# A change to a kernel

A Trainium2 kernel in raw Bass. Each change is traced through the code before it is run; then its result is given, and at the end why.

## The inputs

From the reference program:

~~~python
D_MODEL = 1024
BATCH = 1
SEQ = 256
DEPTH = 1
N_MEM = 256
D_MIX = D_MODEL
DN_HEADS = 4
DN_HEAD_DIM = 128
DN_WIDTH = DN_HEADS * DN_HEAD_DIM
CONV_WIDTH = 4
CHUNK = 64
S5_WIDTH = D_MIX - DN_WIDTH
S5_CH_PER_GROUP = 16
S5_GROUPS = S5_WIDTH // S5_CH_PER_GROUP
S5_STATE = 64
X_HEADS = 4
X_HEAD_DIM = D_MODEL // X_HEADS
D_FF = -(-8 * D_MODEL // (3 * 256)) * 256
EPS = 1e-6
OFF_Q = 0
OFF_K = OFF_Q + DN_WIDTH
OFF_V = OFF_K + DN_WIDTH
OFF_Z = OFF_V + DN_WIDTH
OFF_A = OFF_Z + DN_WIDTH
OFF_B = OFF_A + DN_HEADS
OFF_U = OFF_B + DN_HEADS
D_IN = OFF_U + S5_WIDTH
DEPTH_2 = 2
HEAD_DIM = 64
N_HEADS = D_MODEL // HEAD_DIM
N_SB_HEADS = N_HEADS // 2
N_MOBA_HEADS = N_HEADS - N_SB_HEADS
N_FOX_HEADS = N_HEADS
Q_BLOCK = 128
MOBA_BLOCK = 256
MOBA_TOPK = 3
ROPE_THETA = 10000.0
MEM_LEN = 256
XA_HEADS = 4
XA_HEAD_DIM = 64
XA_DIM = XA_HEADS * XA_HEAD_DIM
D_FF_2 = 2816
CONV_WIDTH_2 = 3
RMS_EPS = 1e-6
NEG_INF = -1e9
N_EVEN = (DEPTH_2 + 1) // 2
N_ODD = DEPTH_2 // 2
def setup_inputs(seed=0):
    out = dict(first_inputs(seed))
    for name, value in second_inputs(seed + 1).items():
        if name != "x":
            out[name + "_2"] = value
    return out
def setup_inputs(seed=0):
    import zlib
    import numpy as np
    out = dict(_drawn_inputs(seed))
    spreads = {}
    factors = {'norm_mix_g': 3.097,
     'dn_norm_g': 4.849,
     's5_a_re': 8.0,
     's5_a_im': 3.014,
     's5_b_re': 4.348,
     's5_b_im': 4.272,
     's5_c_re': 4.276,
     's5_c_im': 4.274,
     's5_log_dt': 3.15,
     's5_b_glu': 8.0,
     'norm_x_g': 8.0,
     'norm_mem_g': 8.0,
     'norm_ffn_g': 3.123,
     'norm_mix_g_2': 3.486,
     'norm_xa_g_2': 8.0,
     'norm_mem_g_2': 8.0,
     'norm_ffn_g_2': 2.951,
     'ffn_conv_b_2': 2.914,
     'final_norm_g_2': 2.791}
    for name, (base, spread) in spreads.items():
        noise = np.random.default_rng([zlib.crc32(name.encode()), seed]).standard_normal(out[name].shape)
        drawn = base * np.exp(spread * noise) if base else spread * noise
        out[name] = __import__('jax').numpy.asarray(drawn.astype(out[name].dtype))
    for name, factor in factors.items():
        out[name] = (out[name] * factor).astype(out[name].dtype)
    return out
~~~

## The kernel

This version passes the check below. Parts that the changes do not touch are left out, as marked.

~~~python
import itertools
from contextlib import ExitStack
import numpy as np
import concourse.bass as bass
from concourse import mybir
P = 128
T = 256
D = 1024
KD = D // P
TT = T // P
F32, F32R, BF16, I32 = mybir.dt.float32, mybir.dt.float32r, mybir.dt.bfloat16, mybir.dt.int32
ACT = mybir.ActivationFunctionType
# ... lines 13 to 15 left out
NF = 22
# ... lines 17 to 49 left out
SLOT = {x: s for s, x in enumerate(in_turn())}
ROW_OF = [ROW[name] + j for name, j in SLOT]
FIRST = {name: SLOT[name, 0] for name in ROW}
SHAPE = {name: (k, m) for name, _, k, m in LINEARS}
KIND = {name: kind for name, kind, _, _ in LINEARS}
STEPS = [(name, j) for name in ("w_in", "m_k1", "m_v1", "m_k0", "m_v0", "x_v", "x_k")
         for j in range(SHAPE[name][0] * SHAPE[name][1] // 8)]
ARG_AT = {4 + 3 * n: n for n in range(8)}
IN_AT = {5 + 3 * n: n for n in range(8)}
# ... lines 59 to 76 stand in the diff
ROPE_Q_AT = {2 * p + 1: p for p in range(4, 8)}
ROPE_K_AT = {2 * p + 2: p for p in range(4, 8)}
# ... lines 79 to 145 left out
    def inc(self, label, *events, by=1):
        sem = self.sem(label)
        self.counts[label] += by
        for e in events:
            assert e not in self.events, e
            self.events[e] = (label, self.counts[label])
        return sem, by
    def at(self, event):
        if self.known is None:
            return self.sem("first_pass"), 1
        label, value = self.known[event]
        return self.sem(label), value
# ... lines 158 to 168 left out
def build(nc, io, known):
    with ExitStack() as ctx:
        sig = Signals(nc, ctx, known)
        inc, at, last = sig.inc, sig.at, sig.last
# ... lines 173 to 188 left out
        R, MR1, MR2 = (sb(n, [P, T])[:] for n in ("rstd", "mem_rstd1", "mem_rstd2"))
        RC = sb("rstd_cols", [P, 3, TT])
        SQ = sb("squares", [P, 2, T])
        SMALL = sb("small", [P, 512])
        ONES_D = sb("ones_d", [P, P])
        MEM_SQ = sb("mem_squares", [P, 2, T])
# ... lines 195 to 197 left out
        bank = [PS[:, i, :] for i in range(8)]
# ... lines 199 to 207 left out
        def par(name, i=0, rows=slice(0, P), n=1):
            return PARS[rows, PAR[name] + i:PAR[name] + i + n]
# ... lines 210 to 214 left out
        eps_c, one_c, half_pi_c = con("eps", 1), con("one", 1), con("half_pi", 1)
# ... lines 216 to 236 left out
        CAX = area(8192, 16, 32)
# ... lines 238 to 241 left out
        ABBT = V1F[:, 0:1024].rearrange("p (a b c) -> p a b c", a=2, b=4)
        CARE, NCARE = (V1F[:, 1024 + 512 * i:1536 + 512 * i].rearrange("p (a b) -> p a b", a=16) for i in range(2))
        NCAIM = area(15360, 16, 32)
        LAG0 = area(15872, 4, 32)
# ... lines 246 to 249 left out
        BBT = area(17920, 2, 4, P)
# ... lines 251 to 264 left out
        GATE = sb("gates", [P, 2, T])
# ... lines 266 to 318 left out
        def _(pe):
# ... lines 320 to 408 left out
            def s5_turn():
# ... lines 410 to 416 left out
                ins.then_inc(*inc("s5_pe", "s5_turned"))
            def s5_lag0():
                pe.wait_ge(*at("s5_cneg"))
                for c, to in ((0, CRE), (1, CIM)):
                    for t in range(16):
                        q = 32 * (t % 4)
                        ins = mm(bank[5][q:q + 32, 32 * (t // 4):32 * (t // 4) + 32], BB[c][:, t, :], to[:, t, :],
                                 start=c == 0 and t < 4, stop=c == 1, tile_position=(0, q), skip_group_check=True)
                ins.then_inc(*inc("s5_pe", "s5_lag0_ps"))
            def s5_in(n):
                if n:
                    pe.wait_ge(*at(("s5_v", n - 1)))
                pe.wait_ge(*at("s5_bbt"))
                pe.wait_ge(*at(("u", n // 2)))
                for c in range(2):
                    for half, w in enumerate((ABBT, BBT)):
# ... lines 433 to 437 left out
                ins.then_inc(*inc("s5_pe", ("s5_bu", n)))
            def s5_out(g):
# ... lines 440 to 446 stand in the diff
                for t, q, _, _ in tiles:
                    mm(even[q:q + 32, :], LAG0[q:q + 32, g, :], U[q:q + 32, g, 0:P], start=True, stop=False,
                       tile_position=(q, q), skip_group_check=True)
                for i, (c, ca) in enumerate(((CRE, CARE), (NCRE, NCARE), (CIM, NCAIM), (CIM, NCAIM))):
# ... lines 451 to 504 left out
            def delta_y(l):
                pe.wait_ge(*at(("bk", min(l, 4))))
                if l:
                    pe.wait_ge(*at(("x", l)))
                b = take(("y", l))
                for n in range(8):
                    if l < 5:
                        for q, r in enumerate(BAND):
                            ins = mm(b[r, 32 * n:32 * n + 32], DTC[l % 3][r, n, :],
                                     XC[r, n, :] if l else con("ident32", 32, rows=r), start=True, stop=True,
                                     tile_position=(32 * q, 32 * q), skip_group_check=True)
                    elif l == 5:
                        for q in (0, 2):
                            ins = mm(b[BAND[q + 1], 32 * n:32 * n + 32], LT[BAND[q], n, 32 * q + 32:32 * q + 64],
                                     XC[BAND[q], n, :], start=True, stop=True, tile_position=(32 * q, 32 * q + 32),
                                     skip_group_check=True)
                    else:
                        ins = mm(b[64:128, 64 * n:64 * n + 64], LT[0:64, n, 64:128], X64[0:64, n, :], start=True,
                                 stop=True, tile_position=(0, 64), skip_group_check=True)
                ins.then_inc(*inc("delta_pe", ("y", l)))
# ... lines 525 to 583 left out
            def delta_on(i):
                pe.wait_ge(*at(("o_sq", i)))
                b = take(("on", i))
                mm(b[:, 0:T], con("ones_h", P), SQ[:, i % 2, :], start=True, stop=True).then_inc(
                    *inc("delta_pe", ("on", i)))
            def delta_vt():
                for half in range(2):
                    b = take(("vt", half))
# ... lines 592 to 594 left out
                    ins.then_inc(*inc("delta_pe", ("vt", half)))
                b = take("kt")
                for h in range(4):
                    ins = tp(b[:, h * P:(h + 1) * P], QKV[:, 4 + h, 0:P], ident)
                ins.then_inc(*inc("delta_pe", "kt"))
            for s, (name, j) in enumerate(STEPS):
# ... lines 601 to 607 stand in the diff
                                 stop=True, skip_group_check=True)
                    ins.then_inc(*inc("sums_done", ("sum", "mem2", KD - 1), ("sum", "mem1", KD - 1)))
                if s in OUT_AT:
                    s5_out(OUT_AT[s])
                middle = None
# ... lines 613 to 618 stand in the diff
                if s == KS_AT:
                    delta_ks()
                if s == VN1_AT:
                    delta_vn(1)
                if s == O1_AT:
                    delta_o1()
                for i in ON_AT.get(s, ()):
                    delta_on(i)
                if KIND[name] == "fm":
                    fm(name, j, x, lambda k: ("whole", ready, k), ahead_of={4: middle} if middle else ())
# ... lines 629 to 637 left out
                if s == 4:
                    s5_lag0()
                if s - 1 in L2_AT:
                    delta_l2(L2_AT[s - 1])
                if s == GATES_AT:
                    delta_gates()
                if s == BETA_AT:
# ... lines 645 to 662 stand in the diff
                    if name in ("m_o0", "m_o1") and m >= 2:
                        mean_square("f1" if name == "m_o0" else "f2", m - 2)
            residual("w_out", B, lambda k: ("mix_lo", "mix", k))
            HALF = (slice(0, 64), slice(64, 128))
# ... lines 667 to 929 left out
        def _(act):
            do = nc.scalar.activation
            done = [FIRST["x_v"]]
            def ahead(s):
                while done[0] <= min(s + SPLIT_SLOTS - 1, SLOTS - 1):
                    n = done[0]
                    act.wait_ge(*at(("w_raw", n)))
                    if not whole(n - SPLIT_SLOTS):
                        act.wait_ge(*at(("slot", n - SPLIT_SLOTS)))
                    do(WHI[:, n % SPLIT_SLOTS, :], RAW[:, n % RAW_SLOTS, :], ACT.Copy).then_inc(
                        *inc("w_hi_made", ("w_hi", n)))
                    done[0] += 1
# ... lines 942 to 945 left out
            def square(tag, m, src, ready, scale=1.0):
# ... lines 947 to 951 left out
                do(dst, src, ACT.Square, scale=scale).then_inc(*inc("squares", ("sq", tag, m)))
            def hi(tag, m, x, src, ready, after=None, key="a_hi"):
# ... lines 954 to 956 left out
                do(x[0][:, m, :], src, ACT.Copy).then_inc(*inc("input_hi", (key, tag, m)))
            def hi_gained(tag, m, x, src, g, ready):
                act.wait_ge(*at(ready))
                do(x[0][:, m, :], src, ACT.Copy, scale=par(g, m)).then_inc(*inc("input_hi", ("a_hi", tag, m)))
            def rstd(tag, dst, src=None, scale=1.0, rows=slice(0, P)):
                act.wait_ge(*at(("sum", tag, KD - 1)))
                do(dst, bank[2][:, 0:T] if src is None else src, ACT.Ln, bias=eps_c).then_inc(*inc("rstd", ("r_ln", tag)))
                act.wait_ge(*at(("r_ln", tag)))
                do(dst, dst, ACT.Exp, scale=-0.5).then_inc(*inc("rstd", ("r", tag)))
# ... lines 966 to 968 left out
            def s5_trig():
                act.wait_ge(*at("s5_turns"))
                do(SMALL[:, 96:112], SMALL[:, 80:96], ACT.Abs).then_inc(*inc("s5_act", "s5_abs"))
# ... lines 972 to 974 left out
                do(SMALL[:, 128:144], SMALL[:, 96:112], ACT.Sin, scale=-SIN_2PI, bias=par("half_pi")).then_inc(
# ... lines 976 to 978 left out
            do(SMALL[:, 0:16], par("log_dt", n=16), ACT.Exp).then_inc(*inc("s5_act", "s5_dt"))
            do(SMALL[0:4, 504:505], par("a_log", rows=slice(0, 4)), ACT.Exp).then_inc(*inc("s5_act", "exp_a_log"))
# ... lines 981 to 987 left out
            silu_set()
            act.wait_ge(*at("c_re"))
# ... lines 990 to 995 stand in the diff
            def s5_tables(n):
                er_, ei_ = TABLES[n % 2]
# ... lines 998 to 1000 left out
                do(ei_, TR, ACT.Sin, scale=SIN_2PI).then_inc(*inc("s5_act", ("s5_ei", n)))
                do(er_, TR, ACT.Abs).then_inc(*inc("s5_act", ("s5_eabs", n)))
                act.wait_ge(*at(("s5_eabs", n)))
                do(er_, er_, ACT.Sin, scale=-SIN_2PI, bias=half_pi_c).then_inc(*inc("s5_act", ("s5_e", n)))
            def conv_first(c):
                act.wait_ge(*at(("xs", c)))
                do(QKV[:, c, :], XS[:, c % 2, :], ACT.Copy, scale=par("conv_w", 36 + c)).then_inc(
# ... lines 1008 to 1011 left out
            def tok_out(name, nh, dst, i, tts=range(TT)):
                w = min(SHAPE[name][1], 4) * P
                for tt in tts:
                    act.wait_ge(*at((name, nh, tt)))
                    do(dst[:, tt, nh * w:(nh + 1) * w], acc((name, nh, tt))[:, 0:w], ACT.Copy,
                       scale=RC[:, i, tt:tt + 1]).then_inc(
                        *inc("tok_out", (name, "out", nh, tt), ("acc", (name, nh, tt))))
            turn = delta_banks(bank)
            def delta_l2_squares(i):
# ... lines 1021 to 1024 left out
                do(XS, QKV[:, 2 * i:2 * i + 2, :], ACT.Square).then_inc(*inc("delta_act", ("qk_sq", i)))
            def delta_l2_norm(i):
# ... lines 1027 to 1029 left out
                do(RN, turn[("l2", i)][0].rearrange("p (a b) -> p a b", a=2), ACT.Ln, bias=eps_c, scale=-1.0).then_inc(
                    *inc("delta_act", ("free", ("l2", i))))
                act.wait_ge(*last("delta_act"))
# ... lines 1033 to 1044 stand in the diff
                    act.wait_ge(*at(("dt_arg", half)))
                    do(DT[:, 4 * half:4 * half + 4, :], DT[:, 4 * half:4 * half + 4, :], ACT.Exp).then_inc(
                        *inc("delta_act", ("dt_exp", half)))
                    b = turn[("gb", half)][0].rearrange("p (a b) -> p a b", a=2)
                    do(E1[:, 2 * half:2 * half + 2, :], b[:, :, P:T], ACT.Exp).then_inc(
                        *inc("delta_act", ("free", ("gb", half))))
                act.wait_ge(*at("col_args"))
                do(SMALL[:, 436:444], SMALL[:, 436:444], ACT.Exp).then_inc(*inc("delta_act", "col_exps"))
            def delta_ys(l):
# ... lines 1054 to 1059 left out
                ins.then_inc(*inc("delta_act", ("ys", l), ("free", ("y", l))))
            def delta_s1():
                act.wait_ge(*at("s1"))
                do(S1, turn["s1"][0].rearrange("p (a b) -> p a b", a=4), ACT.Copy).then_inc(
                    *inc("delta_act", "s1s", ("free", "s1")))
            def delta_ot(c):
# ... lines 1066 to 1068 left out
                do(OT[:, :, c * P:(c + 1) * P], turn[("o", c)][0].rearrange("p (a b) -> p a b", a=4),
                   ACT.Copy).then_inc(*inc("delta_act", ("ot", c), ("free", ("o", c))))
            def delta_o_sq(i):
                if i >= 2:
                    act.wait_ge(*at(("on", i - 2)))
                act.wait_ge(*at(("ot", 1)))
                do(SQ[:, i % 2, :], OT[:, i, :], ACT.Square).then_inc(*inc("delta_act", ("o_sq", i)))
            def delta_on(i):
                act.wait_ge(*at(("on", i)))
                if i >= 2:
                    act.wait_ge(*at(("o_n", i - 2)))
                do(ORN[:, i % 2, :], turn[("on", i)][0][:, 0:T], ACT.Ln, bias=eps_c).then_inc(
                    *inc("delta_act", ("free", ("on", i))))
                act.wait_ge(*last("delta_act"))
                do(ORN[:, i % 2, :], ORN[:, i % 2, :], ACT.Exp, scale=-0.5).then_inc(*inc("delta_act", ("orn", i)))
            def delta_rhs():
                for half in range(2):
                    b = turn[("vt", half)][0]
                    act.wait_ge(*at(("vt", half)))
                    act.wait_ge(*at("cols_out"))
                    for i in range(4):
                        h, c = 2 * half + i // 2, i % 2
                        ins = do(RHS[:, 2 * h + c, :], b[:, i * P:(i + 1) * P], ACT.Copy,
                                 scale=SMALL[:, 420 + 8 * c + 4 + h:420 + 8 * c + 5 + h])
                    ins.then_inc(*inc("delta_act", ("rhs", half), ("free", ("vt", half))))
                act.wait_ge(*at("kt"))
                for h in range(4):
                    ins = do(KDEC[:, h, :], turn["kt"][0][:, h * P:(h + 1) * P], ACT.Copy,
                             scale=SMALL[:, 436 + h:437 + h])
                ins.then_inc(*inc("delta_act", "kdec", ("free", "kt")))
            def gained(tag, m, dst, src, g):
                act.wait_ge(*at(tag[0:4]))
                do(dst[:, m, :], src[:, m, :], ACT.Copy, scale=par(g, m)).then_inc(
                    *inc("mem_gained", ("whole", tag, m)))
            for s, (name, j) in enumerate(STEPS):
                if s in LEVEL_AT:
                    delta_ys(LEVEL_AT[s])
                if s == KS_AT:
                    delta_ot(0)
                if s == O1_AT:
                    delta_ot(1)
                    for i in range(2):
                        delta_o_sq(i)
                    ln_exp()
# ... lines 1113 to 1121 stand in the diff
                if 5 <= s < 17:
                    conv_first(s - 5)
                if 7 <= s < 19:
# ... lines 1125 to 1130 stand in the diff
                    m = MEM_SUMS_AT[s]
                    square("mem2", m, MEM2[:, m, :], "mem2")
                    square("mem1", m, MEM1[:, m, :], "mem1")
                if s in MEM2B_AT:
# ... lines 1135 to 1141 stand in the diff
                    silu_set()
                for m in MEM1_AT.get(s, ()):
                    act.wait_ge(*at("mem1"))
                    act.wait_ge(*at(("slot", FIRST["m_v1"] + 1)))
                    do(BH[:, m, :], MEM1[:, m, :], ACT.Copy, scale=par("g_mem", m)).then_inc(
# ... lines 1147 to 1150 left out
                if s == 26:
                    act.wait_ge(*at("ab"))
# ... lines 1153 to 1159 stand in the diff
                if s in L2_AT:
                    delta_l2_squares(L2_AT[s])
                if name in ("m_v0", "m_v1") and j == 1:
                    act.wait_ge(*at(("rc", "mem2")))
                    tok_out(name, 0, VM[:, int(name[3]), :, :], 2)
                if name == "x_v" and j % 4 == 3:
                    act.wait_ge(*at(("rc", "mem1")))
# ... lines 1167 to 1173 stand in the diff
                    do(YS, YS, ACT.Gelu_apprx_tanh).then_inc(*inc("delta_act", "gelu"))
                if 40 <= s < 44:
                    m = s - 40
                    hi("glu", m, A, YS[:, m, :], "gelu", after=("slot", FIRST["m_v0"] + 1), key="glu_hi")
            def glu_out(m):
                ahead(FIRST["glu"] + m // 2)
# ... lines 1180 to 1185 stand in the diff
                glu_out(m)
            for m in range(4):
                hi("mix", 4 + m, B, YS[:, m, :], ("y_g", m), key="mix_hi")
            def residual(name, tag, g):
                K, M = SHAPE[name]
                for m in range(KD):
                    ahead(FIRST[name] + (m * K + K - 1) // 8)
                    hi_gained(tag, m, A, H[:, m, :], g, ("h", tag, m))
                    square(tag, m, H[:, m, :], ("h", tag, m))
                ahead(FIRST[name] + K * M // 8)
# ... lines 1196 to 1206 left out
            def values_hi(tag, p, src, n=1):
                act.wait_ge(*at(("o", tag, p)))
                do(BH[:, p * n:(p + 1) * n, :], src, ACT.Copy).then_inc(*inc("values_hi", ("o_hi", tag, p)))
# ... lines 1210 to 1217 left out
            def x_turned(h):
# ... lines 1219 to 1221 left out
                do(XPROBT[:, h % 2, :, :], bank[2 + h].rearrange("p (a b) -> p a b", a=2), ACT.Copy).then_inc(
# ... lines 1223 to 1232 left out
            def pair_turned(tag, p):
# ... lines 1234 to 1237 left out
                do(turned[p], PS[:, b:b + 2, 0:384], ACT.Copy).then_inc(*inc("probs_turned", ("pt", tag, p)))
# ... lines 1239 to 1243 left out
            def memory_turned(tag, h):
                act.wait_ge(*at(("tp", tag, h)))
                do(MPROBT[h // 2][:, h % 2, :, :], bank[2 + h].rearrange("p (a b) -> p a b", a=2), ACT.Copy).then_inc(
# ... lines 1247 to 1273 left out
            def rope_angles():
                act.wait_ge(*at("rope_arg"))
                do(SIN, RT, ACT.Sin).then_inc(*inc("rope_act", "sin"))
                do(COS, RT, ACT.Abs).then_inc(*inc("rope_act"))
                act.wait_ge(*last("rope_act"))
                do(COS, COS, ACT.Sin, scale=-1.0, bias=half_pi_c).then_inc(*inc("rope_act", "cos"))
            def ffn(name, tag, tag_next, g_next, conv=None):
                silu_set()
                s = FIRST[name]
                for f in range(NF + 1):
                    if f < NF:
                        for g in range(2):
                            ahead(s)
                            s += 1
                            if conv is not None:
# ... lines 1289 to 1291 left out
                                do(FC[:, 2 * (f % 2) + g, :], FS[:, 2 * (f % 3) + g, :], ACT.Identity,
                                   scale=par(f"cw{conv}", 88 + g * NF + f), bias=par(f"cb{conv}", g * NF + f)).then_inc(
# ... lines 1294 to 1323 left out
            do(MR2, MR2, ACT.Exp, scale=-0.5).then_inc(*inc("rstd", "mx0_second"))
            def sb_logs(p):
# ... lines 1326 to 1329 left out
                do(a, PS[:, b:b + 2, 0:384], ACT.Abs).then_inc(*inc("sb_act"))
                act.wait_ge(*last("sb_act"))
                do(a, a, ACT.Exp, scale=-1.0).then_inc(*inc("sb_act"))
                act.wait_ge(*last("sb_act"))
                do(a, a, ACT.Ln, bias=one_c).then_inc(*inc("sb_act", ("sb_ln", p)))
            def sb_weights(p):
                act.wait_ge(*at(("sb_arg", p)))
                do(SBA[p % 2], SBA[p % 2], ACT.Exp).then_inc(*inc("sb_act", ("sb_a", p)))
# ... lines 1338 to 1364 left out
            do(CK[0:96, :], CQ[0:96, :], ACT.Abs).then_inc(*inc("rope_act"))
            act.wait_ge(*last("rope_act"))
            do(CK[0:96, :], CK[0:96, :], ACT.Exp, scale=-1.0).then_inc(*inc("rope_act"))
            act.wait_ge(*last("rope_act"))
            do(CK[0:96, :], CK[0:96, :], ACT.Ln, bias=one_c[0:96, :]).then_inc(*inc("rope_act", "fox_ln"))
# ... lines 1370 to 1389 left out
        def _(dve):
            v = nc.vector
            done = [FIRST["x_v"]]
            def ahead(s):
                while done[0] <= min(s + SPLIT_SLOTS - 1, SLOTS - 1):
                    n = done[0]
                    if not lo_on_pool(n):
                        dve.wait_ge(*at(("w_hi", n)))
                        v.tensor_tensor(WLO[:, n % SPLIT_SLOTS, :], RAW[:, n % RAW_SLOTS, :],
                                        WHI[:, n % SPLIT_SLOTS, :].bitcast(F32), ALU.subtract).then_inc(
                            *inc("w_lo_made", ("w_lo", n)))
                    done[0] += 1
# ... lines 1402 to 1404 left out
            def lo_gained(tag, m, x, src, g):
                dve.wait_ge(*at(("a_hi", tag, m)))
                v.scalar_tensor_tensor(x[1][:, m, :], src, par(g, m), x[0][:, m, :].bitcast(F32),
                                       ALU.mult, ALU.subtract).then_inc(*inc("input_lo", ("a_lo", tag, m)))
            def lo(tag, m, x, src, key=("a_hi", "a_lo")):
                dve.wait_ge(*at((key[0], tag, m)))
                v.tensor_tensor(x[1][:, m, :], src, x[0][:, m, :].bitcast(F32), ALU.subtract).then_inc(
                    *inc("input_lo", (key[1], tag, m)))
            v.memset(ONES_D[:], 1.0 / D).then_inc(*inc("vector_step", "ones"))
# ... lines 1414 to 1419 left out
            v.reciprocal(den, den).then_inc(*inc("vector_step", "s5_den"))
# ... lines 1421 to 1423 left out
            for m in range(KD):
                v.tensor_scalar(XG[:, m, :], H[:, m, :], par("g_mix", m), None, ALU.mult).then_inc(
# ... lines 1426 to 1429 left out
            def s5_inputs():
# ... lines 1431 to 1437 left out
                step(v.tensor_tensor(BBX[1], BRE, wide(ci), ALU.mult), label="s5_vec")
                v.tensor_tensor(BB[0], BB[0], BBX[0], ALU.subtract)
                step(v.tensor_tensor(BB[1], BB[1], BBX[1], ALU.add), "s5_bb", label="s5_vec")
            def s5_inputs_before():
                v.tensor_tensor(ABB[0], BB[0], wide(a_real), ALU.mult)
                v.tensor_tensor(ABX[0], BB[1], wide(a_imag), ALU.mult)
                v.tensor_tensor(ABB[1], BB[1], wide(a_real), ALU.mult)
# ... lines 1445 to 1456 stand in the diff
                v.tensor_tensor(CARE, CRE, wide(a_real), ALU.mult)
                step(v.tensor_tensor(CAX, CIM, wide(a_imag), ALU.mult), label="s5_vec")
# ... lines 1459 to 1468 stand in the diff
                for j in range(2):
                    ins = v.tensor_scalar(TI[:, j, :], even_times, turns[:, 2 * n + j:2 * n + j + 1], ROUND,
                                          ALU.mult, ALU.add)
                step(ins, label="s5_vec")
                step(v.tensor_scalar(TI, TI, ROUND, None, ALU.subtract), label="s5_vec")
                for j in range(2):
                    ins = v.scalar_tensor_tensor(TR[:, j, :], even_times, turns[:, 2 * n + j:2 * n + j + 1],
                                                 TI[:, j, :], ALU.mult, ALU.subtract)
                ins.then_inc(*inc("s5_vec", ("s5_arg", n)))
            def s5_scan(n):
# ... lines 1479 to 1485 left out
                else:
                    dve.wait_ge(*at("s5_lag0_ps"))
# ... lines 1488 to 1492 left out
                step(v.tensor_tensor(vi_, vi_, TI, ALU.subtract), label="s5_vec")
# ... lines 1494 to 1497 left out
                ins.then_inc(*inc("s5_vec", ("s5_z", n)))
            def s5_back(n):
                er_, ei_ = TABLES[n % 2]
                vr_, vi_ = TURNED[n % 2]
                dve.wait_ge(*at(("s5_z", n)))
# ... lines 1503 to 1506 left out
                ins.then_inc(*inc("s5_vec", ("s5_x", n)))
            def s5_y(g):
                dve.wait_ge(*at(("s5_c", g)))
                halves = lambda x: x.rearrange("p (t k) -> p t k", t=2)
                v.scalar_tensor_tensor(YS[:, g, :].rearrange("p (k t) -> p t k", t=2), halves(U[:, g, :]),
                                       par("s5_d", g), halves(bank[2][:, T:2 * T]), ALU.mult, ALU.add).then_inc(*inc("s5_vec", ("s5_y", g)))
# ... lines 1513 to 1522 left out
            def w_in_out(m):
                dve.wait_ge(*at(("w_in", m)))
                t = ("w_in", m)
                if m < 4:
                    dst, ev = U[:, m, :], ("u", m)
                elif m < 16:
                    dst, ev = XS[:, m % 2, :], ("xs", m - 4)
                elif m < 20:
                    dst, ev = Z[:, m - 16, :], ("z", m - 16)
                if 6 <= m < 16:
                    dve.wait_ge(*at(("conv", m - 6)))
                if m < 4:
                    even_odd = lambda x: x.rearrange("p (k t) -> p t k", t=2)
                    v.tensor_tensor(dst.rearrange("p (t k) -> p t k", t=2), even_odd(acc(t)[:, 0:T]), even_odd(R[:]),
                                    ALU.mult).then_inc(*inc("w_in_out", ev, ("acc", t)))
                elif m < 20:
                    v.tensor_tensor(dst, acc(t)[:, 0:T], R[:], ALU.mult).then_inc(*inc("w_in_out", ev, ("acc", t)))
                else:
                    v.tensor_tensor(GATE[0:4, 0, :], acc(t)[0:4, 0:T], R[0:4, :], ALU.mult)
                    v.tensor_tensor(GATE[32:36, 1, :], acc(t)[32:36, 0:T], R[32:36, :], ALU.mult).then_inc(
                        *inc("w_in_out", "ab", ("acc", t)))
# ... lines 1544 to 1547 left out
            def scaled(name, m, dst, r, scale=1.0):
                t = (name, m)
                dve.wait_ge(*at((name, m)))
                v.scalar_tensor_tensor(dst, acc(t)[:, 0:T], scale, r, ALU.mult, ALU.mult).then_inc(
# ... lines 1552 to 1556 left out
                v.scalar_tensor_tensor(QKV[:, 2 * i:2 * i + 2, :], QKV[:, 2 * i:2 * i + 2, :],
                                       P ** -0.5 if i < 2 else 1.0, RN, ALU.mult, ALU.mult).then_inc(
                    *inc("delta_vec", ("qk_n", i)))
# ... lines 1560 to 1566 stand in the diff
                step(v.tensor_tensor(GATE[0:4, 0, :], GATE[0:4, 0, :], sp_, ALU.add))
                step(v.tensor_scalar(sp_, GATE[0:4, 0, :], SMALL[0:4, 504:505], -1.0, ALU.mult, ALU.mult))
# ... lines 1569 to 1575 stand in the diff
                    dve.wait_ge(*at(name))
                    step(v.tensor_copy(COL.rearrange("p (c x) -> p c x", c=2)[:, :, 4 * i:4 * i + 4],
                                       turn[name][0][:, 0:8].rearrange("p (c x) -> p c x", c=2)),
                         ("free", name), *(["cols_out"] if i else []))
                for half in range(2):
                    dve.wait_ge(*at(("gb", half)))
                    for i in range(4):
                        h, c = 2 * half + i // 2, i % 2
                        ins = v.tensor_scalar(DT[:, 4 * half + i, :],
                                              turn[("gb", half)][0][:, (h % 2) * T + c * P:(h % 2) * T + (c + 1) * P],
                                              COL[:, 8 * c + h:8 * c + h + 1], 0.0, ALU.subtract, ALU.min)
                    g_last = turn[("gb", half)][0].rearrange("p (a b) -> p a b", a=2)[:, :, P - 1]
                    v.tensor_tensor(SMALL[:, 436 + 2 * half:438 + 2 * half], g_last, COL[:, 2 * half:2 * half + 2],
                                    ALU.subtract).then_inc(*inc("delta_vec", ("dt_arg", half)))
# ... lines 1590 to 1624 left out
            def delta_first():
                dve.wait_ge(*at(("bk", 0)))
                v.tensor_tensor(XTC, id32, DTC[0], ALU.subtract).then_inc(*inc("delta_vec", ("xt", 0)))
                dve.wait_ge(*at(("y", 0)))
                v.tensor_tensor(XC, id32, eight(("y", 0)), ALU.subtract).then_inc(
# ... lines 1630 to 1674 left out
            def delta_o_norm(i):
                dve.wait_ge(*at(("orn", i)))
                step(v.scalar_tensor_tensor(OT[:, i, :], OT[:, i, :], par("dn_g"), ORN[:, i % 2, :], ALU.mult,
                                            ALU.mult), ("o_n", i), label="delta_vec")
                v.tensor_tensor(OT[:, i, :], OT[:, i, :], Z[:, i, :], ALU.mult).then_inc(
                    *inc("delta_vec", ("o_n2", i)))
            for s, (name, j) in enumerate(STEPS):
# ... lines 1682 to 1695 left out
                ahead(s)
                for m in MEM1_AT.get(s, ()):
                    dve.wait_ge(*at(("a_hi", "mem1", m)))
                    v.scalar_tensor_tensor(BL[:, m, :], MEM1[:, m, :], par("g_mem", m), BH[:, m, :].bitcast(F32),
                                           ALU.mult, ALU.subtract).then_inc(*inc("input_lo", ("whole", "mem1", m)))
# ... lines 1701 to 1703 left out
                    s5_arg(ARG_AT[s])
                if s in SCAN_AT:
# ... lines 1706 to 1717 stand in the diff
                if s == 1:
                    s5_inputs_before()
                if name in ("m_k0", "m_k1"):
                    l = int(name[3])
# ... lines 1722 to 1728 stand in the diff
                    s5_y(Y_AT[s])
                if s - 1 in L2_AT:
                    delta_norm(L2_AT[s - 1])
                if s == GATES_AT - 1:
                    delta_gate_rows()
                if s == GATES_AT:
                    delta_cols()
                if s == GATES_AT + 1:
                    delta_decays()
                if s == KK_AT:
# ... lines 1739 to 1741 left out
                        couple(l)
                if s == Y0_AT:
# ... lines 1744 to 1749 stand in the diff
                v.tensor_tensor(YS[:, m, :], YS[:, m, :], SG[:, m, :], ALU.mult).then_inc(
                    *inc("delta_vec", ("y_g", m)))
# ... lines 1752 to 1757 left out
            def square_sum(tag, m):
                if m and tag in SUMMED:
# ... lines 1760 to 1762 left out
                    v.tensor_tensor(SS, SS, SQ[:, sq_slot(tag, m), :], ALU.add).then_inc(
# ... lines 1764 to 1777 left out
            def values_lo(tag, p, src, n=1):
                dve.wait_ge(*at(("o_hi", tag, p)))
                s = slice(p * n, (p + 1) * n)
                v.tensor_tensor(BL[:, s, :], src, BH[:, s, :].bitcast(F32), ALU.subtract).then_inc(
# ... lines 1782 to 1784 left out
            def head_max(tag, key, b, o, e):
                dve.wait_ge(*at(("s", tag, key)))
                to = SMALL[:, o + e:o + e + 3].rearrange("p (a b) -> p a b", b=1)[:, 0:3:2, 0]
                v.tensor_reduce(to, b.rearrange("p (a b) -> p a b", a=2), AX.X, ALU.max, negate=True).then_inc(
# ... lines 1789 to 2048 left out
        def _(pool):
# ... lines 2050 to 2100 left out
            def lo_part(n):
                if lo_on_pool(n):
                    pool.wait_ge(*at(("w_hi", n)))
                    g.tensor_tensor(WLO[:, n % SPLIT_SLOTS, :], RAW[:, n % RAW_SLOTS, :],
                                    WHI[:, n % SPLIT_SLOTS, :].bitcast(F32), ALU.subtract).then_inc(
                        *inc("w_lo_pool", ("w_lo", n)))
            for m in range(1, KD):
                for i, tag in enumerate(("mem2", "mem1")):
# ... lines 2109 to 2111 left out
                    g.tensor_tensor(MEM_SQ[:, i, :], MEM_SQ[:, i, :], SQ[:, sq_slot(tag, m), :], ALU.add).then_inc(
# ... lines 2113 to 2116 left out
            for n in range(FIRST["x_v"], SLOTS):
                lo_part(n)
        return sig.events
def delta_banks(bank):
# ... lines 2121 to 2132 stand in the diff
    for i, s in enumerate(steps):
        b = (5, 6, 7)[i % 3] if i < 4 else (6, 7, 3, 4, 5)[(i - 4) % 5]
# ... lines 2135 to 2197 left out
def kernel(**inputs):
# ... lines 2199 to 2201 left out
    w_in = a["w_in"][0]
# ... lines 2203 to 2225 left out
    def put(name, x, rows=P):
# ... lines 2227 to 2273 left out
~~~

## The check

Each version is built for the chip and then run in the instruction-level simulator with its race detector on. The run must end, and the outputs must be finite and agree with the reference within bounds. A version can fail by a data race, a semaphore race, a deadlock, NaN or inf, wrong values, a read of memory that it has not written, or a refusal by the build. The simulator fills memory that was never written with NaN and refuses most reads of bytes that still belong to an earlier tile.

## Change 1, to the kernel above

~~~diff
--- before.py
+++ after.py
@@ -59,18 +59,18 @@
 SCAN_AT = {6 + 3 * n: n for n in range(8)}
 TABLES_AT = {5 + 3 * n: n for n in range(8)}
 BACK_AT = {7 + 3 * n: n for n in range(8)}
-OUT_AT = {11 + 6 * g: g for g in range(4)}
-Y_AT = {12 + 6 * g: g for g in range(4)}
+OUT_AT = {13: 0, 18: 1, 24: 2, 29: 3}
+Y_AT = {14: 0, 19: 1, 25: 2, 30: 3}
 L2_AT = {25 + i: i for i in range(4)}
-GATES_AT, BETA_AT, KK_AT, Y0_AT = 29, 30, 31, 32
-LEVEL_AT = {33 + i: i + 1 for i in range(6)}
-VT_AT = 34
-VN0_AT, KS_AT, VN1_AT, O1_AT = 39, 40, 41, 42
-ON_AT = {43: (0, 1), 44: (2, 3)}
+GATES_AT, BETA_AT, KK_AT, Y0_AT = 29, 30, 31, 33
+LEVEL_AT = {34 + i: i + 1 for i in range(6)}
+VT_AT = 32
+VN0_AT, KS_AT, VN1_AT, O1_AT = 40, 41, 42, 43
+ON_AT = {44: (0, 1)}
 MEM2B_AT = {6 + m: m for m in range(KD)}
 MEM2A_AT = {14 + m: m for m in range(KD)}
 MEM1_AT = {25 + i: range(2 * i, 2 * i + 2) for i in range(4)}
-MEM_SUMS_AT = {6 + m: m for m in range(KD)}
+MEM_SUMS_AT = {11 + m: m for m in range(KD)}
 SB_SCORES_AT = {2 * p + 2: p for p in range(4)}
 SB_CUM_AT = {2 * p + 4: p for p in range(4)}
 SB_VALUES_AT = {2 * p + 5: p for p in range(4)}
@@ -440,7 +440,7 @@
                 if g:
                     pe.wait_ge(*at(("s5_y", g - 1)))
                 pe.wait_ge(*at(("s5_x", 2 * g + 1)))
-                for e in ("s5_ncre", "s5_ncare", "s5_lag0"):
+                for e in ("s5_ncre", "s5_ncare", "s5_ncaim", "s5_lag0"):
                     pe.wait_ge(*at(e))
                 tiles = [(4 * g + i, 32 * i, PRODUCTS[i // 2], i % 2) for i in range(4)]
                 even, odd = (bank[2][:, T + P * i:T + P * (i + 1)] for i in range(2))
@@ -601,7 +601,7 @@
                 x, ready = {"w_in": (XG, "x"), "m_k1": (MEM2B, "mem2b"), "m_v1": (MEM2B, "mem2b"),
                             "m_k0": (MEM2, "mem2a"), "m_v0": (MEM2, "mem2a"), "x_v": (B, "mem1"),
                             "x_k": (B, "mem1")}[name]
-                if s == 15:
+                if s == 20:
                     for i, tag in enumerate(("mem2", "mem1")):
                         pe.wait_ge(*at(("ssq", tag, KD - 1)))
                         ins = mm(bank[5][:, i * T:(i + 1) * T], ONES_D[:], MEM_SQ[:, i, :], start=i == 0,
@@ -613,6 +613,8 @@
                 if s in LEVEL_AT:
                     delta_y(LEVEL_AT[s])
                     middle = lambda: delta_p(LEVEL_AT[s])
+                if s == Y0_AT:
+                    middle = lambda: delta_y(0)
                 if s == VN0_AT:
                     delta_vn(0)
                     middle = delta_s1
@@ -645,18 +647,18 @@
                     delta_betas()
                 if s == KK_AT:
                     delta_kk()
-                if s == 17:
+                if s == 22:
                     rstd_cols("mem2", MR2, bank[6])
                     rstd_cols("mem1", MR1, bank[7])
                 if s in IN_AT:
                     s5_in(IN_AT[s])
-                if s == Y0_AT:
-                    delta_y(0)
                 if s == VT_AT:
                     delta_vt()
             glu = lambda m: fm("glu", m, A, lambda k: ("glu_lo", "glu", k))
             for m in range(4):
                 glu(m)
+                if m < 2:
+                    delta_on(2 + m)
             def residual(name, x, x_ready, ahead_of=()):
                 for m in range(KD):
                     fm(name, m, x, x_ready, ahead_of=ahead_of if m == 0 else ())
@@ -990,6 +992,15 @@
             do(NCRE, CRE, ACT.Copy, scale=-1.0).then_inc(*inc("s5_act", "s5_ncre"))
             act.wait_ge(*at("c_im"))
             do(CIM, CIM, ACT.Copy, scale=-1.0).then_inc(*inc("s5_act", "s5_cneg"))
+            def s5_channel_major():
+                act.wait_ge(*at("s5_turned"))
+                for first, to in ((3, BBT), (6, ABBT)):
+                    for c in range(2):
+                        ins = do(to[:, c, :, :], bank[first + c][:, :].rearrange("p (a b) -> p a b", a=4), ACT.Copy)
+                ins.then_inc(*inc("s5_act", "s5_bbt"))
+            def s5_lag0():
+                act.wait_ge(*at("s5_lag0_ps"))
+                do(LAG0, bank[5][:, 0:P].rearrange("p (a b) -> p a b", a=4), ACT.Copy).then_inc(*inc("s5_act", "s5_lag0"))
             def s5_ncare():
                 act.wait_ge(*at("s5_care"))
                 do(NCARE, CARE, ACT.Copy, scale=-1.0).then_inc(*inc("s5_act", "s5_ncare"))
@@ -1033,12 +1044,12 @@
                 do(RN, RN, ACT.Exp, scale=-0.5).then_inc(*inc("delta_act", ("rn", i)))
             def delta_gate_rows():
                 act.wait_ge(*at("ab"))
-                do(SMALL[0:4, 160:416], GATE[0:4, 0, :], ACT.Abs, bias=par("dt_bias", rows=slice(0, 4))).then_inc(
+                do(MEM_SQ[0:4, 0, :], GATE[0:4, 0, :], ACT.Abs, bias=par("dt_bias", rows=slice(0, 4))).then_inc(
                     *inc("delta_act"))
                 act.wait_ge(*last("delta_act"))
-                do(SMALL[0:4, 160:416], SMALL[0:4, 160:416], ACT.Exp, scale=-1.0).then_inc(*inc("delta_act"))
+                do(MEM_SQ[0:4, 0, :], MEM_SQ[0:4, 0, :], ACT.Exp, scale=-1.0).then_inc(*inc("delta_act"))
                 act.wait_ge(*last("delta_act"))
-                do(SMALL[0:4, 160:416], SMALL[0:4, 160:416], ACT.Ln, bias=one_c[0:4, :]).then_inc(
+                do(MEM_SQ[0:4, 0, :], MEM_SQ[0:4, 0, :], ACT.Ln, bias=one_c[0:4, :]).then_inc(
                     *inc("delta_act", "softplus_ln"))
             def delta_exps():
                 for half in range(2):
@@ -1113,9 +1124,7 @@
                 if s in ON_AT:
                     for i in ON_AT[s]:
                         delta_on(i)
-                    if s + 1 in ON_AT:
-                        for i in ON_AT[s + 1]:
-                            delta_o_sq(i)
+                        delta_o_sq(i + 2)
                 ahead(s)
                 if s == VN0_AT:
                     delta_s1()
@@ -1125,6 +1134,10 @@
                     conv_silu(s - 7)
                 if s in TABLES_AT:
                     s5_tables(TABLES_AT[s])
+                if s == 4:
+                    s5_channel_major()
+                if s == 5:
+                    s5_lag0()
                 if s == 6:
                     s5_ncare()
                 if s in MEM_SUMS_AT:
@@ -1135,7 +1148,7 @@
                     gained("mem2b", MEM2B_AT[s], MEM2B, MEM2, "g2_mem1")
                 if s in MEM2A_AT:
                     gained("mem2a", MEM2A_AT[s], MEM2, MEM2, "g2_mem0")
-                if s == 15:
+                if s == 20:
                     ln_exp()
                     rstd("mem2", MR2, bank[5][:, 0:T])
                     rstd("mem1", MR1, bank[5][:, T:2 * T])
@@ -1153,7 +1166,6 @@
                     do(GATE[32:36, 1, :], GATE[32:36, 1, :], ACT.Sigmoid).then_inc(*inc("delta_act", "beta_rows"))
                     ln_exp()
                 if s == 27:
-                    act.wait_ge(*at(("s5_z", 7)))
                     delta_gate_rows()
                 if s - 1 in L2_AT:
                     delta_l2_norm(L2_AT[s - 1])
@@ -1167,7 +1179,7 @@
                     tok_out(name, j // 4, V1, 1)
                 if s == GATES_AT + 1:
                     delta_exps()
-                if s == VT_AT:
+                if s == VT_AT + 1:
                     delta_rhs()
                 if s == 37:
                     act.wait_ge(*at(("s5_y", 3)))
@@ -1180,6 +1192,8 @@
                 act.wait_ge(*at(("glu", m)))
                 do(SG[:, m, :], acc(("glu", m))[:, 0:T], ACT.Sigmoid,
                    bias=par("b_glu", m)).then_inc(*inc("delta_act", ("sg", m), ("acc", ("glu", m))))
+            for i in (2, 3):
+                delta_on(i)
             for m in range(4):
                 hi("mix", m, B, OT[:, m, :], ("o_n2", m), after=("slot", FIRST["x_k"] + 7), key="mix_hi")
             for m in range(4):
@@ -1445,12 +1459,6 @@
                 step(v.tensor_tensor(ABX[1], BB[0], wide(a_imag), ALU.mult), label="s5_vec")
                 v.tensor_tensor(ABB[0], ABB[0], ABX[0], ALU.subtract)
                 step(v.tensor_tensor(ABB[1], ABB[1], ABX[1], ALU.add), "s5_abb", label="s5_vec")
-            def s5_channel_major():
-                dve.wait_ge(*at("s5_turned"))
-                for first, to in ((3, BBT), (6, ABBT)):
-                    for c in range(2):
-                        ins = v.tensor_copy(to[:, c, :, :], bank[first + c][:, :].rearrange("p (a b) -> p a b", a=4))
-                ins.then_inc(*inc("vector_step", "s5_bbt"))
             def s5_outputs():
                 dve.wait_ge(*at("c_re"))
                 dve.wait_ge(*at("s5_cneg"))
@@ -1459,10 +1467,7 @@
                 step(v.tensor_tensor(CARE, CARE, CAX, ALU.add), "s5_care", label="s5_vec")
                 v.tensor_tensor(NCAIM, CIM, wide(a_real), ALU.mult)
                 step(v.tensor_tensor(CAX, CRE, wide(a_imag), ALU.mult), label="s5_vec")
-                v.tensor_tensor(NCAIM, NCAIM, CAX, ALU.subtract)
-                dve.wait_ge(*at("s5_lag0_ps"))
-                v.tensor_copy(LAG0, bank[5][:, 0:P].rearrange("p (a b) -> p a b", a=4)).then_inc(
-                    *inc("s5_vec", "s5_lag0"))
+                v.tensor_tensor(NCAIM, NCAIM, CAX, ALU.subtract).then_inc(*inc("s5_vec", "s5_ncaim"))
             even_times = con("trow", T).rearrange("p (k t) -> p t k", t=2)[:, 0, :]
             def s5_arg(n):
                 dve.wait_ge(*at(("s5_e", n - 1) if n else "s5_abb"))
@@ -1560,7 +1565,7 @@
             COL = SMALL[:, 420:436]
             def delta_gate_rows():
                 dve.wait_ge(*at("softplus_ln"))
-                sp_ = SMALL[0:4, 160:416]
+                sp_ = MEM_SQ[0:4, 0, :]
                 dve.wait_ge(*at("exp_a_log"))
                 step(v.tensor_scalar(GATE[0:4, 0, :], GATE[0:4, 0, :], par("dt_bias", rows=slice(0, 4)), 0.0,
                                      ALU.add, ALU.max))
@@ -1569,7 +1574,7 @@
                 for c in range(2):
                     s = slice(c * P, (c + 1) * P)
                     ins = v.tensor_tensor_scan(GATE[0:4, 0, s], one_c[0:4, :].to_broadcast([4, P]),
-                                               SMALL[0:4, 160 + c * P:160 + (c + 1) * P], 0.0, ALU.mult, ALU.add)
+                                               MEM_SQ[0:4, 0, c * P:(c + 1) * P], 0.0, ALU.mult, ALU.add)
                 ins.then_inc(*inc("vector_step", "g_rows"))
             def delta_cols():
                 for i, name in enumerate(("g_cols", "b_cols")):
@@ -1706,12 +1711,9 @@
                     s5_scan(SCAN_AT[s])
                 if s in BACK_AT:
                     s5_back(BACK_AT[s])
-                if s == 4:
-                    w_in_out(4)
-                    s5_channel_major()
                 if s == 5:
                     s5_outputs()
-                if name == "w_in" and s != 4:
+                if name == "w_in":
                     w_in_out(j)
                 if s == 0:
                     s5_inputs()
@@ -1722,7 +1724,7 @@
                     scaled(name, j, KM[:, l, j, :], MR2[:])
                 if name == "x_k":
                     scaled("x_k", j, K1[:, j, :], MR1[:])
-                if s == 17:
+                if s == 22:
                     cols("mem2", 2, bank[6])
                     cols("mem1", 1, bank[7])
                 if s in Y_AT:
@@ -1744,6 +1746,9 @@
                     delta_first()
                 if 40 <= s < 44:
                     lo("glu", s - 40, A, YS[:, s - 40, :], ("glu_hi", "glu_lo"))
+            ahead(FIRST["glu"])
+            for i in (2, 3):
+                delta_o_norm(i)
             ahead(FIRST["glu"] + 1)
             def glu_gate(m):
                 dve.wait_ge(*at(("sg", m)))
@@ -2121,12 +2126,9 @@
     steps = [("l2", i) for i in range(4)] + [("gb", 0), ("gb", 1), "g_cols", "b_cols", ("bb", 0), ("bb", 1)]
     for half in range(2):
         steps += [("kk", half), ("qk", half)]
-    steps.append(("y", 0))
-    for s in sorted(LEVEL_AT):
-        l = LEVEL_AT[s]
+    steps += [("vt", 0), ("vt", 1), "kt", ("y", 0)]
+    for l in range(1, 7):
         steps += [("y", l), ("p2", l), ("p1", l)] if l < 6 else [("y", l), ("p1", l)]
-        if s == VT_AT:
-            steps += [("vt", 0), ("vt", 1), "kt"]
     steps += [("vn", 0), "s1", "ks", ("o", 0), ("vn", 1), ("o", 1)]
     steps += [("on", i) for i in range(4)]
     turn, last_in = {}, {}
~~~

### Trace

1. The hunks, in order.
- Schedule: `OUT_AT` 11,17,23,29 becomes 13,18,24,29; `Y_AT` 12,18,24,30 becomes 14,19,25,30. VT moves to 32 and Y0 to 33; the levels start at 34; VN0 to O1 move to 40..43; `ON_AT` keeps only 44. `MEM_SUMS_AT` becomes 11..18.
- PE: `s5_out` also waits `s5_ncaim`. Memory sums into bank 5 move 15 to 20, `rstd_cols` (banks 6, 7) 17 to 22. `delta_y(0)` becomes a middle at 33, and `delta_on(2), (3)` go between the glu matmuls.
- ACT: takes over the BBT/ABBT copies (banks 3, 4, 6, 7) and the LAG0 copy (bank 5). Softplus scratch moves from SMALL to `MEM_SQ[0:4, 0, :]`. `rstd` moves to 20, the `s5_z` 7 wait goes, `delta_rhs` runs at 33, and `delta_on(2), (3)` follow `glu_out`.
- DVE: loses those copies, gains event `s5_ncaim`, reads MEM_SQ, runs `cols` at 22, and runs `delta_o_norm(2), (3)` after the loop.
- `delta_banks`: vt and kt come before y 0.

2. Step numbers. `w_in_out` shows w_in with m up to 20, so w_in is s=0..20. The memory projections have 256 columns, two slots each: m_k1 21,22; m_v1 23,24; m_k0 25,26; m_v0 27,28. Then x_v is 29..36 and x_k 37..44. This agrees with `if 40 <= s < 44` and ON at 44.

3. S5 copies on ACT. ABBT and BBT are written after `s5_turned`, and PE `s5_in` waits `s5_bbt`. LAG0 is written after `s5_lag0_ps`; `s5_out` waits `s5_lag0`. The PE writes bank 5 again at 20, after `s5_out(0)` at 13 passed that wait. `s5_act` is incremented by ACT only in the printed lines, and `s5_ncaim` sits on DVE's `s5_vec`. Both engines may read PSUM and write SBUF. The removed DVE block used to order NCAIM through `s5_lag0`; the new `s5_ncaim` wait replaces that. Closed.

4. MEM_SQ as scratch. Pool's adds end before `("ssq", tag, KD - 1)`, which the PE waits for at 20. ACT's `rstd` waits `("sum", tag, KD-1)` at 20 before it overwrites MEM_SQ at 27. DVE reads after `softplus_ln`. Dropping the `s5_z` 7 wait: the scratch no longer lies in SMALL, and DVE's `g_rows` at 28 follows scan 7 at 27 and `s5_back(7)`'s wait on `("s5_z", 7)`, so the PE's gate writes are still behind the S5 bank reads. Closed.

5. Memory squares. Mem2 square m runs at 11+m, the in-place `mem2a` gain of m at 14+m, so the square still reads first: m=0 at 11 and 14, m=7 at 18 and 21. Closed for order.

6. Who orders MR2 before `scaled("m_k1", 0, ..., MR2[:])` at DVE s=21? ACT writes it at 20: `rstd("mem2", MR2, bank[5][:, 0:T])`, Ln and then Exp. `scaled` waits only `dve.wait_ge(*at((name, m)))`. The PE matmul of m_k1 reads MEM2B, whose gains ran at 6..13, so its completion does not imply the Exp. DVE scan 5 at 21 waits for tables made at ACT s=20, ahead of `rstd`. Before the change, `cols` at DVE s=17 consumed the PE's `rstd_cols`, whose input is MR2, and came ahead of step 21. Now `cols` is at 22, and in the body it stands after `scaled`, so both m_k1 reads precede it. No printed wait replaces it. DVE lines 1682-1695 and 1701-1703 are left out and could hold one; so could a `w_hi` wait in `ahead(21)` if SPLIT_SLOTS is at least 9, which is also unprinted.

7. Products of S5. `s5_out` picks `PRODUCTS[i // 2]` for i=0..3, so two sets serve n=2g and n=2g+1, which suggests that set n%2 is reused every second n. `s5_back(n)` waits `("s5_z", n)`, then has four unprinted lines and `ins.then_inc(... ("s5_x", n))`. What keeps `s5_back(2)` from overwriting set 0 while `s5_out(0)` reads it?
 - Before: `s5_y(0)` at DVE s=12 waits `("s5_c", 0)`; `s5_back(2)` follows at 13. Likewise y1 at 18 before back 4 at 19, and y2 at 24 before back 6 at 25.
 - After: out(0) is issued at PE s=13, back(2) runs at DVE s=13, and y(0) only at 14. y(1) is at 19 with back(4), y(2) at 25 with back(6), and the body places `s5_back` before `s5_y`.
 So the ordering by `s5_y` is lost for g=0, 1, 2. `s5_z` 2 depends on `s5_bu` 2, which the PE issued at s=11, before out(0), so it gives nothing. A wait inside the four unprinted lines would cover it; four products would fill those lines exactly, though a loop with a wait would also fit.

8. Bank 2 columns T..2T: out(g) waits `s5_y` g-1, and y(g) waits `s5_c` g. Out 1 at 18 follows y 0 at 14, and out 3 at 29 follows y 2 at 25. Closed.

9. `delta_banks` by index: gb 6,7; g_cols 3; b_cols 4; bb 5,6; kk/qk 7,3,4,5; vt 6,7; kt 3; y0 4; y1 5; p2 of level 1 gets 6, freed by `("free", ("vt", 0))` on ACT at 33 before level 1 at 34. PE issues vt at 32 and y0 at 33, in table order. Closed.

10. Could the tail deadlock? DVE runs `ahead(FIRST["glu"])`, then `delta_o_norm(2)` waits `orn` 2, which ACT makes after all four `glu_out`. Glu is two slots, and `ahead` covers FIRST+SPLIT_SLOTS-1, so their lo parts exist once SPLIT_SLOTS is at least 2. PE `delta_on(2)` needs `o_sq` 2, made by ACT at 44 after `on` 0. ACT's `ahead(FIRST+1)` needs raw slot FIRST+SPLIT_SLOTS, whose earlier tenant's lo part is already made. No cycle.

11. Weighing. Two orderings that rested on schedule position are gone in the printed code: the product sets rewritten by `s5_back(2)` at 13 while PE `s5_out(0)` reads them, and MR2 read at 21 with the `cols` chain only at 22. The first comes earlier. Either is an unordered access in SBUF that the race detector would report. Hidden waits could cover both, so the forecast, a data race, is not certain. The remaining areas closed.

Verdict before the run: it fails with a data race (chance of passing: 35 in 100).

### Result

The version failed with a data race.

~~~text
RaceCondition: Single-core race (core 0)
READ(mem_rstd2) without proper synchronization with prior op WRITE(mem_rstd2) which is Activation instruction #99, but this READ is only synchronized with Activation instructions through #96.
Prior Instruction I-11333 : ACT Activation wait:S[rstd]>=3 out=[dt.float32@mem_rstd2_set:[[256, 128], [1, 256]]] in=[dt.float32@mem_rstd2_set:[[256, 128], [1, 256]], 0, -0.5, 0] func=ActivationFunctionType.Exp  update:S[rstd]++1
Current Instruction I-14066 : DVE TensorScalarPtr wait:S[product_done]>=22 out=[dt.float32@k_mem2_set+512:[[1024, 128], [1, 256]]] in=[dt.float32@banks_set+512:[[4096, 128], [1, 256]], 1, dt.float32@mem_rstd2_set:[[256, 128], [1, 256]]] op0=AluOpType.mult reverse0=False op1=AluOpType.mult reverse1=False apply_transpose=False is_tensor_scalar_addr=False is_scalar_tensor_tensor=True is_tensor_tensor_scan=False negate_second_output=False  update:S[scaled_out]++1
~~~

## Trying a fix

Step 6 found this fault. The READ of `mem_rstd2` is `scaled` on DVE at s=21, waiting only `S[product_done]>=22`; the WRITE is ACT's `Exp`, Activation #99, while DVE is synchronized through #96. Moving `cols` from 17 to 22 set it off. DVE needs the event `("r", "mem2")` before reading.

~~~diff
--- before.py
+++ after.py
@@ -1721,4 +1721,5 @@
                     s5_inputs_before()
                 if name in ("m_k0", "m_k1"):
+                    dve.wait_ge(*at(("r", "mem2")))
                     l = int(name[3])
                     scaled(name, j, KM[:, l, j, :], MR2[:])
~~~

The wait puts the final `Exp` into MR2 before both m_k1 reads. MR1 is first read by `scaled` at 37, after `cols` at 22. ACT reaches the `Exp` at 20 from the PE's sums of the same step, which need nothing of DVE's s=21, so no cycle appears. Later `rstd` increments follow the counted ones on ACT. The product sets of step 7 went unreported at 13, so a left-out wait likely covers them; a fault later than s=21 may still be hidden. Chance of passing: 77 in 100.

The patched version deadlocked.

~~~text
DeadlockException: Deadlock detected!
simulate(): machine quiescent with 29 timeline(s) still parked — deadlock:
  core 0 I-11587: parked on SemWait { wait: SyncWait { sync_type: semaphore, id: 140, ant_name: Some("delta_vec"), wait_mode: sem_ge_imm, wait_value: Some(46), wait_reg: None }, receive_overhead_ns: 4 }
  core 0 I-14366: parked on SemWait { wait: SyncWait { sync_type: semaphore, id: 138, ant_name: Some("w_hi_made"), wait_mode: sem_ge_imm, wait_value: Some(19), wait_reg: None }, receive_overhead_ns: 7 }
  core 0 I-14368: parked on DeviceAcquire { device: Engine { engine: DVE, component: WAIT_STAGE }, role: OTHER, parts: DeviceParts { mask: 65535, mode: 0 } }
  core 0 I-14370: parked on DeviceAcquire { device: Engine { engine: DVE, component: WAIT_STAGE }, role: OTHER, parts: DeviceParts { mask: 65535, mode: 0 } }
[cut]
~~~

### A second try, on top of the first

The first fault is gone: `mem_rstd2` is no longer reported, and another fault that it hid now shows, a deadlock. DVE's I-14366 waits for `w_hi_made` 19. ACT starts at `FIRST["x_v"]`, 29, so that is slot 47, or `FIRST["glu"]` + 2. With SPLIT_SLOTS likely 3, `ahead(44)` ends at 46; the line `ahead(FIRST["glu"])` which the change added asks for 47 ahead of `delta_o_norm(2)`. ACT makes 47 in `glu_out(0)`. The line numbers put the `glu_out(m)` call after the first `hi("mix", ...)` loop, contrary to step 10, and that loop waits for `("o_n2", 2)`, likely the parked `delta_vec` 46 of I-11587. DVE makes that event behind its own wait. The cut message names no engine for I-11587. This repair frees the norms of 47; the `ahead(FIRST["glu"] + 1)` below makes it later.

~~~diff
--- before.py
+++ after.py
@@ -1748,5 +1748,4 @@
                 if 40 <= s < 44:
                     lo("glu", s - 40, A, YS[:, s - 40, :], ("glu_hi", "glu_lo"))
-            ahead(FIRST["glu"])
             for i in (2, 3):
                 delta_o_norm(i)
~~~

With SPLIT_SLOTS at 3, `ahead(44)` already covers both glu slots, 45 and 46, so the PE reaches `delta_on(3)`. ACT gets `orn` 2 and 3, DVE norms them, the mix loop ends, and `glu_out` makes 47 and 48 for `ahead(FIRST["glu"] + 1)`, as before the change. The inferred SPLIT_SLOTS is one risk; a race in the tail, which no run has passed yet, is the other. Chance of passing: 84 in 100.

The patched version passed the check.

The run passes, so both faults are gone under the check; the patched version was not run on a chip. The second patch cures the deadlock. It gives up making slot 47's low part before the norms. Moving ACT's `delta_on(2), (3)` and the first mix loop after the `glu_out` calls might also break the cycle; it was not run. That SPLIT_SLOTS is 3 remains a guess. "MR1 is first read by `scaled` at 37" is false: the PE's `rstd_cols("mem1", MR1, bank[7])` reads it at 22.

## Why change 1 failed

Before the change, DVE's `cols` likely protected the m_k1 reads: it consumed what the PE's `rstd_cols` computes from MR2, and stood ahead of them. The Trainium skill's architecture overview gives the deciding rule: engines run in parallel and synchronize only through semaphores. A chip could therefore scale the memory keys with an unfinished MR2 (not run).

The second fault follows from the same rule. Each engine's stream is in order, so a wait holds back everything behind it. Two engines that each wait for something behind the other's wait never move. Before the change DVE had no glu `ahead` in front of `delta_o_norm(2)` and `(3)`, so nothing closed this cycle.

The trace in hindsight. The forecast of a data race was right. Step 6 decided it, and the first run after the repair no longer reports that race.

Step 11 goes too far where it says of the product sets and MR2 alike "Either is an unordered access in SBUF": the reported race is MR2 alone. The patched version keeps the step 7 schedule and passes, so that suspicion was no fault under this check. Its cover likely sits in the unprinted lines of `s5_back`, which step 7 allowed for.

Step 6's doubt about a hidden wait in the left-out DVE lines is settled: none covered the read. The pass also supports the closures of steps 3, 4, 5, 8 and 9 in the simulator.

Step 10 misplaces ACT's `delta_on(2), (3)`; step 1's "follow `glu_out`" holds only of the definition. They stand after the body of `def glu_out`, but before the loop that calls it, so `orn` 2 is not made "after all four `glu_out`". Step 10's "No cycle" is therefore wrong: it missed the wait of `hi("mix", 2, ...)` ahead of `glu_out(0)`. The deadlock in the first try, and the pass once DVE's early `ahead` was cut, bear this out. Step 11's "The remaining areas closed" falls with it.

To carry over. When a schedule change delays a producer or a consumer whose wait also covered later reads, list every read of that buffer that now comes before the wait, and check that each has its own path to the last write. When it moves work across engines' tails, place each call, not its definition, in its engine's order before ruling out a cycle.
